# A change to a kernel

A Trainium2 kernel in Tile. Each change is traced through the code before it is run; then its result is given, and at the end why.

## The inputs

From the reference program:

~~~python
D_MODEL = 1024
BATCH = 1
SEQ = 256
DEPTH = 2
GRID_W = 64
CTX_LEN = 256
D_CONV = 512
CONV_K = 31
D_SSD = 512
SSD_HEADDIM = 64
SSD_HEADS = D_SSD // SSD_HEADDIM
SSD_GROUPS = 2
SSD_STATE = 128
SSD_CONV_K = 5
SSD_CHUNK = 128
D_BC = SSD_GROUPS * SSD_STATE
D_XBC = D_SSD + 2 * D_BC
D_MIX = D_CONV + D_SSD
D_IN = 2 * D_CONV + D_SSD + D_XBC + 2 * SSD_HEADS
MOE_GROUPS = 4
MOE_PER_GROUP = 4
N_EXPERTS = MOE_GROUPS * MOE_PER_GROUP
MOE_TOPK = 2
EXPERT_FF = 256
RMS_EPS = 1e-6
LN_EPS = 1e-5
DEPTH_2 = 4
CHUNK = 64
N_MIXERS = 3
EPS = 1e-6
N_FOX = (DEPTH_2 + 2) // 3
N_S5 = (DEPTH_2 + 1) // 3
N_POOL = DEPTH_2 // 3
FOX_HEADS = 16
FOX_HEAD_DIM = D_MODEL // FOX_HEADS
Q_BLOCK = 128
FOX_IN = 3 * D_MODEL + FOX_HEADS
FORGET_BIAS_CENTER = 3.0
S5_GROUP = 16
S5_GROUPS = D_MODEL // S5_GROUP
S5_STATE = 64
S5_DT_MIN = 1e-3
S5_DT_MAX = 1e-1
POOL_WINDOWS = (2, 4, 8, 16)
POOL_GROUPS = len(POOL_WINDOWS)
POOL_WIDTH = D_MODEL // POOL_GROUPS
F32 = jnp.float32
def setup_inputs(seed=0):
    out = dict(first_inputs(seed))
    for name, value in second_inputs(seed + 1).items():
        if name != "x":
            out[name + "_2"] = value
    return out
def setup_inputs(seed=0):
    import zlib
    import numpy as np
    out = dict(_drawn_inputs(seed))
    spreads = {}
    factors = {'g_mix': 3.019,
     'conv_ln_g': 5.606,
     'conv_ln_b': 5.427,
     'ssd_conv_b': 7.797,
     'd_skip': 64.0,
     'ssd_norm_g': 8.363,
     'b_router_group': 39.857,
     'b_router_expert': 27.828,
     's5_a_re_2': 64.0,
     's5_b_re_2': 2.92,
     's5_b_im_2': 2.849,
     's5_c_re_2': 2.9,
     's5_c_im_2': 2.858,
     'pool_b_2': 8.0,
     'g_ffn': 4.906,
     'conv_b': 2.727}
    for name, (base, spread) in spreads.items():
        noise = np.random.default_rng([zlib.crc32(name.encode()), seed]).standard_normal(out[name].shape)
        drawn = base * np.exp(spread * noise) if base else spread * noise
        out[name] = jnp.asarray(drawn.astype(out[name].dtype))
    for name, factor in factors.items():
        out[name] = (out[name] * factor).astype(out[name].dtype)
    return out
~~~

## The kernel

This version passes the check below. Parts that the changes do not touch are left out, as marked.

~~~python
from contextlib import ExitStack
import concourse.bass as bass
import concourse.tile as tile
from concourse import mybir
from concourse._compat import with_exitstack
F32 = mybir.dt.float32
F32R = mybir.dt.float32r
I32 = mybir.dt.int32
BF16 = mybir.dt.bfloat16
AF = mybir.ActivationFunctionType
ALU = mybir.AluOpType
AX = mybir.AxisListType
PSUM = bass.MemoryType.PSUM
P = 128
D = 1024
KC = D // P
T = 256
# ... lines 18 to 22 left out
N_EXP = 16
class Net:
    def __init__(self, ctx, tc, inp, out):
        self.ctx, self.tc, self.nc, self.i, self.out = ctx, tc, tc.nc, inp, out
        self.cp = ctx.enter_context(tc.tile_pool(name="consts", bufs=1))
# ... lines 28 to 30 left out
    def mm(self, out, a, b, start, stop):
        return self.nc.tensor.matmul(out, a, b, start=start, stop=stop, skip_group_check=True)
    def mm3(self, out, wh, wl, xh, xl, start, stop):
        self.mm(out, wh, xh, start, False)
        self.mm(out, wh, xl, False, False)
        self.mm(out, wl, xh, False, stop)
    def split(self, hi, lo, src, lo_eng=None):
        self.nc.scalar.activation(hi, src, AF.Copy)
        (lo_eng or self.nc.vector).tensor_tensor(lo, src, hi.bitcast(F32), op=ALU.subtract)
    def wpool(self, c, raw, w):
        self.wp = c.enter_context(self.tc.tile_pool(name="weights", bufs=1))
        self.wbufs = raw, w
    def raw(self, src, a, n):
        r = self.wp.tile([P, a, n], F32, name="raw", tag="raw", bufs=self.wbufs[0])
        self.nc.sync.dma_start(r, src)
        return r
    def piece(self, src, shape, lo_eng=None, pool=None):
        p, n = pool or (self.wp, self.wbufs[1])
        wh = p.tile([P] + shape, F32R, name="wh", tag="wh", bufs=n)
        wl = p.tile([P] + shape, F32R, name="wl", tag="wl", bufs=n)
        self.split(wh, wl, src, lo_eng)
        return wh, wl
# ... lines 53 to 93 left out
    def rstd(self, r, ps, n, eps=0):
        self.nc.scalar.activation(r, ps, AF.Sqrt, bias=self.eps[:, eps:eps + 1], scale=1.0 / n)
        self.nc.vector.reciprocal(r, r)
    def roots(self, after):
        with self.tc.issue_after(after.ins):
            self.nc.scalar.activation(self.root1, self.eps[:, 0:1], AF.Sqrt)
    def block1(self):
        nc, tc, i = self.nc, self.tc, self.i
        with ExitStack() as c1:
# ... lines 103 to 113 left out
            with tc.tile_pool(name="big", bufs=1) as self.big:
# ... lines 115 to 118 left out
            with tc.tile_pool(name="big1", bufs=1) as big:
# ... lines 120 to 129 left out
            self.b8p = self.ctx.enter_context(tc.tile_pool(name="b8", bufs=1, side="right"))
            self.moe1()
    def mixed(self, l):
        with ExitStack() as c2:
            self.tmp = c2.enter_context(self.tc.tile_pool(name="tmp", bufs=1))
            self.pm = c2.enter_context(self.tc.tile_pool(name="pm", bufs=8, space=PSUM))
# ... lines 136 to 159 left out
        with self.tc.high_priority(offset=-60):
# ... lines 161 to 164 left out
    def params(self, l):
        t = self.c1p.tile([P, VEC], F32, name=f"pv{l}")
        self.nc.sync.dma_start(t, self.i[f"vec{l}"][:, 0:VEC])
        r, at = {}, 0
# ... lines 169 to 175 left out
    def ada(self, l):
        nc, i = self.nc, self.i
        w = i["w_ada"][l].rearrange("(k p) n -> p k n", p=P)
        AD, A, rows = self.AD[l], self.A[l], self.adar
        def turn(b):
            pv = self.PV[l]
            pt = self.pm.tile([P, 4, P], F32, name="adat", tag=self.mmtag)
            for j in range(4):
                nc.tensor.transpose(pt[:, j], rows[:, j], self.ident)
            pt = pt.rearrange("p j (a r) -> p a j r", r=32)
            o = AD[:, 16 * b:16 * b + 16].rearrange("p (a j) s -> p a j s", j=4)
            for a in range(4):
                nc.vector.tensor_tensor(o[:, a], pt[:, a, :, 0:2], pv["b_ada"][:, 16 * b + 4 * a:16 * b + 4 * a + 4, None].to_broadcast([P, 4, 2]), op=ALU.add)
            if b != 1:
                n, at, gn = (0, 8, "g_mix") if b == 0 else (1, 32, "g_ffn")
                nc.vector.scalar_tensor_tensor(A[:, n], AD[:, at:at + 8], 1.0, pv[gn][:, :, None].to_broadcast([P, 8, 2]),
                                               op0=ALU.add, op1=ALU.mult)
# ... lines 193 to 261 left out
    def mixer(self, l):
        nc, i = self.nc, self.i
        last = l == 1
        NS = 1 if last else 2
        NX = T * NS
# ... lines 267 to 288 left out
        bc = lambda t: t[:, None, :].to_broadcast([P, 4, 16])
# ... lines 290 to 295 left out
        nc.vector.tensor_tensor(dta, dt, bc(a), op=ALU.mult)
        l0 = [True] + 17 * [False]
        def proj(r, n):
# ... lines 299 to 303 left out
            wh, wl = self.piece(r, [KC, P])
# ... lines 305 to 326 left out
        rows = self.decays(dta, NS)
# ... lines 328 to 359 left out
        ws, ps = {}, {}
# ... lines 361 to 470 left out
    def conv_norm(self, l, cz, NX):
        nc, pv = self.nc, self.PV[l]
        t = lambda n: self.tmp.tile([P, NX], F32, name=n, tag="t2", bufs=self.t2b)
        pm = self.pm.tile([P, NX], F32, name="mu", tag="mm")
# ... lines 475 to 477 left out
        nc.scalar.activation(mu, pm, AF.Copy, scale=1.0 / 512)
# ... lines 479 to 481 left out
        ps = self.pm.tile([P, NX], F32, name="ssq", tag="mm")
# ... lines 483 to 490 left out
        self.rstd(r, ps, 512, eps=1)
# ... lines 492 to 497 left out
    def decays(self, dta, NS):
        nc, tmp, pm = self.nc, self.tmp, self.pm
# ... lines 500 to 503 left out
        rows = []
        for s in range(NS):
# ... lines 506 to 508 left out
            rows.append(tmp.tile([P, 2, 2, P], F32R, name="rt", tag="rt", bufs=2))
# ... lines 510 to 535 left out
    def ssd(self, l, xbc, xdt, cz, dt, dta, rows, NS, ssq, conv, cnorm):
        nc, pv, tmp, pm = self.nc, self.PV[l], self.tmp, self.pm
# ... lines 538 to 540 left out
        st = self.b16("st", F32)
# ... lines 542 to 545 left out
        def states():
            pw = pm.tile([P, 2, 16], F32, name="pw", tag="mm")
            self.mm(pw[:, 0, 0:8], self.GT, dta[:, 2, 0:8], True, False)
            self.mm(pw[:, 0, 0:8], self.ones, dta[:, 3, 0:8], False, False)
            self.mm(pw[:, 1, 0:8], self.GT, dta[:, 3, 0:8], False, False)
            self.mm(pw[:, 0, 8:16], self.LT, dta[:, 2, 8:16], False, False)
            self.mm(pw[:, 1, 8:16], self.LT, dta[:, 3, 8:16], False, False)
            self.mm(pw[:, 1, 8:16], self.ones, dta[:, 2, 8:16], False, True)
            wst = tmp.tile([P, 2, 16], F32, name="wst")
            nc.scalar.activation(wst, pw, AF.Exp)
            nc.vector.tensor_tensor(wst, wst, dt[:, 2:4], op=ALU.mult)
            yield
            for j in (2, 3):
                pt = pm.tile([P, 512], F32, name="ptx", tag="mm")
                js = slice(j * P, j * P + P)
                for c in range(4):
                    nc.tensor.transpose(pt[:, c * P:c * P + P], xbc[:, c, js], self.ident)
                for d in range(2):
                    nc.vector.tensor_tensor(hd(xw[:, j - 2, d]), hd(pt), wst[:, j - 2, 8 * d:8 * d + 8, None].to_broadcast([P, 8, 64]), op=ALU.mult)
                pb = pm.tile([P, 2, P], F32, name="ptb", tag="mm")
                for g in range(2):
                    nc.tensor.transpose(pb[:, g], xbc[:, 4 + g, js], self.ident)
                nc.scalar.activation(bt[:, j - 2], pb, AF.Copy)
                yield
            for d in range(2):
                ph = pm.tile([P, 512], F32, name="ph", tag="mm")
                for g in range(2):
                    gs = slice(g * T, g * T + T)
                    for j in range(2):
                        self.mm(ph[:, gs], bt[:, j, g], xw[:, j, d, gs], j == 0 and g == 0, j == 1)
                nc.scalar.activation(h0[:, d], ph, AF.Copy)
                yield
        def finish(s, c):
            sl = slice(s * T, s * T + T)
            y = xbc[:, c, sl]
            done = nc.gpsimd.tensor_tensor(y, y, cz[:, 4 + c, sl], op=ALU.mult)
# ... lines 582 to 604 left out
        def head(n, s, c, e):
# ... lines 606 to 627 left out
            py = pm.tile([P, T], F32, name="py", tag="mm")
            for b, (j, d, cols_) in enumerate(((0, 0, slice(0, 2)), (1, 1, slice(2, 4)), (0, 1, 4), (1, 0, 5))):
                for q in range(2):
                    at = slice(b % 2 * P, b % 2 * P + P) if b > 1 else slice(0, T)
# ... lines 632 to 636 left out
        live, n, before = [], 0, states()
        todo = [(s, c, e) for s in reversed(range(NS)) for c in range(4) for e in range(2)]
        half = len(todo) // 2
        sums = []
        while todo or live or later:
            if todo:
                live.insert(0, head(n, *todo.pop(0)))
            live = [g for g in live if next(g, self) is not self]
# ... lines 645 to 664 left out
        for _ in cnorm:
# ... lines 666 to 681 left out
    def moe0(self, cap):
        nc, tc = self.nc, self.tc
        NS, NT, TC = 2, 2 * T, 4
        with ExitStack() as c2:
# ... lines 686 to 693 left out
            def rows(k, pt):
# ... lines 695 to 760 left out
            for e in range(N_EXP + 1):
                if e < N_EXP:
                    gh, gl = ahead
# ... lines 764 to 769 left out
                    _, sidx, wcol, _, _ = self.slot[e // 4]
# ... lines 771 to 798 left out
            for m in added(14):
# ... lines 800 to 802 left out
                done = self.mm(self.ssq, self.ones, sq, m == 0, m == KC - 1)
# ... lines 804 to 836 left out
    def moe1(self):
        nc, tc = self.nc, self.tc
        NT, TC, G, cap = T, 2, 4, 64
        with ExitStack() as c2, ExitStack() as c3:
# ... lines 841 to 847 left out
                def tile(shape, dt, name, tag=None, bufs=1):
                    tag = tag or name
                    if tag == "ph":
                        tag, bufs = "gu", 2
                    return (pa if tag in ("gu", "py") else pb).tile(shape, dt, name=name, tag=tag, bufs=bufs)
# ... lines 853 to 865 left out
            def rows(k, pt):
# ... lines 867 to 901 left out
            acc, ohts = [], []
            def added(p):
                wcol = self.slot[3][2][:, p % 2:p % 2 + 1]
                def part(m):
                    for q in range(2):
                        self.mm(acc[m], y[0][:, q, m * P:m * P + P], ohts[p % 2], p == 6 and q == 0 and m % 2 == 0, p == 7 and q == 1)
# ... lines 908 to 922 left out
            for p in range(N_EXP // 2 + 1):
                if p < N_EXP // 2:
                    g, n = divmod(p, 2)
                    if n == 0 and g < 3:
                        onehot()
                        gts.append(tmp.tile([P, KC, G * cap], F32, name="gt", tag="gt", bufs=2))
                    if p < 6:
                        _, sidx, wcol, _, _ = self.slot[g]
# ... lines 931 to 935 left out
                if p == 7:
                    c3.close()
                    pc = c2.enter_context(tc.tile_pool(name="pacc", bufs=1, space=PSUM))
                    banks = [pc.tile([P, 2, T], F32, name=f"acc{m}") for m in range(KC // 2)]
                    acc = [banks[m // 2][:, m % 2] for m in range(KC)]
# ... lines 941 to 959 left out
    def ahead(self, srcs):
        nc = self.nc
        n, have, two = [0], [], [None]
        def load(src):
# ... lines 964 to 974 left out
            else:
                h = a // 2
                rs = [self.wp.tile([P, h, c], F32, name=t, tag=t, bufs=self.wbufs[1]) for t in ("wh", "wl")]
# ... lines 978 to 987 left out
        for _ in range(12):
# ... lines 989 to 1021 left out
        py = pe.tile([P, 2, 512], F32, name="py", bufs=1)
# ... lines 1023 to 1029 left out
    def tail(self, acc, part, tmp, pe):
        nc, V = self.nc, self.V
# ... lines 1032 to 1049 left out
        nc.scalar.activation(r, self.rs1, AF.Copy, scale=EPS)
# ... lines 1051 to 1058 left out
        self.nc.scalar.activation(h, src, AF.Copy, scale=wcol)
# ... lines 1060 to 1069 left out
    def gathered(self, t, o, cap, pe):
        nc = self.nc
        gh, gl = o[:, 0], o[:, 1]
# ... lines 1073 to 1080 left out
    def expert(self, xh, xl, n, ws, tmp, pe, put, rare=None, early=None, ahead=False):
        nc = self.nc
        def part(w, shape, src):
            if rare is None:
                return self.piece(src, shape)
            r, h, l = (t.rearrange("p (a b) -> p a b", b=shape[-1]) if len(shape) > 1 else t for t in rare)
            nc.sync.dma_start(r, w)
            self.split(h, l, r)
            return h, l
        bank = dict(tag="px", bufs=self.pxb) if rare else {}
        gu = pe.tile([P, 2, 256], F32, name="gu", **(bank or dict(tag="gu", bufs=2)))
        rs, ready = early or [None, None], {}
        half = lambda q, b: part(ws[q][:, 4 * b:4 * b + 4], [4, 256], None if rare else rs[q][:, 4 * b:4 * b + 4])
        for q in range(2):
            if rare is None and rs[q] is None:
                rs[q] = self.raw(ws[q], KC, 256)
            for b in range(2):
                wh, wl = ready.pop((q, b), None) or half(q, b)
# ... lines 1099 to 1119 left out
        py = pe.tile([P, 2, 512], F32, name="py", bufs=1)
        for q in range(2):
            qs = slice(512 * q, 512 * q + 512)
            wh, wl = part(ws[2][:, :, qs], [2, 512], None if rare else rd[:, :, qs])
# ... lines 1124 to 1128 left out
    def spare(self, t, ws):
        rs = [t[:, q] for q in range(2)]
# ... lines 1131 to 1153 left out
    def routed(self, l, NS, f, rows, tmp, pr, nf, xs):
# ... lines 1155 to 1162 left out
        def each(k, xh, xl):
# ... lines 1164 to 1170 left out
        self.mod = self.modulated(l, 1, NS, f, each, xs)
        pl = self.turned(pl, 20, TC, pr, tmp, "ph")
        lg = tmp.tile([P, TC, 20], F32, name="lg")
        nc.vector.tensor_tensor(lg, pl[:, :, 0:20], br[:, None, :].to_broadcast([P, TC, 20]), op=ALU.add)
        nc.vector.tensor_tensor(lg, lg, pl[:, :, 20:40], op=ALU.add)
        return lg
    def route(self, TC, lg, tmp, pr):
# ... lines 1178 to 1181 left out
        b16 = lambda t: t[:, :, :, None].to_broadcast([P, TC, 4, 4])
        tt = lambda o, a, b, op: nc.vector.tensor_tensor(o, a, b, op=op)
# ... lines 1184 to 1186 left out
        rest = t16("p2")
        nc.vector.scalar_tensor_tensor(rest, o1, -1e30, e, op0=ALU.mult, op1=ALU.add)
        _, o2 = self.first_max(rest, "u", tmp, [TC, 4, 4])
        top, sel, kk, comb = t16("s4"), t16("sel"), t16("kk"), t16("comb")
# ... lines 1191 to 1201 left out
        tt(kk, o2, b16(og), ALU.mult)
        todo = [1]
        def weights():
            if not todo:
                return
            todo.pop()
            ge, gs = t4("ge"), tmp.tile([P, TC], F32, name="gs")
            tt(ge, g, gm[:, :, None].to_broadcast([P, TC, 4]), ALU.subtract)
# ... lines 1210 to 1213 left out
            tt(ee, e, b16(m1), ALU.subtract)
# ... lines 1215 to 1222 left out
            tt(es, es, gs[:, :, None].to_broadcast([P, TC, 4]), ALU.mult)
            tt(comb, ee, b16(es), ALU.mult)
        return place, f16(comb), f16(kk), weights
    def slots(self, cap, TC, r, tmp, pr, pairs=False):
        nc = self.nc
        place, comb, kk, weights = r
        FAR = 1 << 20
        G = N_EXP // 4
# ... lines 1231 to 1235 left out
        nc.gpsimd.tensor_copy(c[:, :, :, 1], ip[:, :, None].to_broadcast([P, TC, N_EXP]))
# ... lines 1237 to 1242 left out
        nc.vector.tensor_copy(c[:, :, :, 3], kk)
        self.slot = []
        for g in range(4):
# ... lines 1246 to 1248 left out
            for j in range(TC):
                nc.vector.tensor_tensor(ohr[:, j], place[:, j, gs, None].to_broadcast([P, G, cap]),
                                        slf[:, None, :cap].to_broadcast([P, G, cap]), op=ALU.is_equal)
            if TC == 2:
                nc.scalar.activation(oh, ohr, AF.Copy)
# ... lines 1254 to 1268 left out
            at = None
            if g == 3:
                at = t("at")
                nc.vector.tensor_tensor(at, row, far, op=ALU.add)
            nc.vector.scalar_tensor_tensor(row, row, 2.0, v[:, :, 3], op0=ALU.mult, op1=ALU.add)
            nc.vector.tensor_tensor(sidx, row, far, op=ALU.add)
            self.slot.append((gidx, sidx, wcol, ohr, at))
            if g == 0:
                yield
                weights()
                rest = tmp.tile([P, TC, N_EXP], F32, name="rest", tag="t2", bufs=self.t2b)
                nc.vector.tensor_copy(c[:, :, :, 4], comb)
                nc.vector.tensor_tensor(rest, comb, c[:, :, :, 4], op=ALU.subtract)
                nc.vector.tensor_copy(c[:, :, :, 5], rest)
                nc.vector.tensor_tensor(rest, rest, c[:, :, :, 5], op=ALU.subtract)
                nc.vector.tensor_copy(c[:, :, :, 6], rest)
# ... lines 1285 to 1302 left out
    def homeless(self, cap, TC, r, tmp):
        nc = self.nc
        place, comb, kk, _ = r
# ... lines 1306 to 1311 left out
        nc.vector.tensor_tensor(r, kk, row[:, :, None].to_broadcast([P, TC, N_EXP]), op=ALU.add)
# ... lines 1313 to 1318 left out
    def block2(self):
        nc, tc, i = self.nc, self.tc, self.i
        with ExitStack() as c1:
            self.tmp = c1.enter_context(tc.tile_pool(name="tmp2", bufs=1))
            def banks(n=8):
                self.nbank = n
                return tc.tile_pool(name="pm2", bufs=1, space=PSUM, reuse_waits="tile")
            with banks() as self.pm:
                with tc.high_priority(offset=-400):
                    self.enter2()
                with tc.tile_pool(name="s5p", bufs=1) as self.sp:
                    steps = self.s5_setup()
                    def aside(n=3):
                        with tc.high_priority(offset=-100):
                            for _ in range(n):
                                next(steps, None)
                    self.fox(0, self.V["ffn"][0], aside)
                    aside(1000)
# ... lines 1337 to 1344 stand in the diff
                self.ffn(2, self.V["mix"][3])
                self.fox(1, self.V["ffn"][3])
                self.last()
    def bank(self, shape, dt=F32):
        return self.pm.tile(shape, dt, name="mm", tag="mm", bufs=self.nbank)
    def acc(self):
        b = [self.bank([P, 2, T]) for _ in range(KC // 2)]
        return [b[m // 2][:, m % 2] for m in range(KC)]
    def b8(self, name, dt=F32R):
        return self.b8p.tile([P, KC, T], dt, name=name, tag="b8", bufs=4)
    def setup2(self):
        nc, i = self.nc, self.i
        o = self.cp.tile([P, 106], F32, name="cols")
        nc.sync.dma_start(o, i["vec2"])
        self.V = dict(mix=[o[:, 8 * q:8 * q + 8] for q in range(4)], ffn=[o[:, 32 + 8 * q:40 + 8 * q] for q in range(4)],
                      final=o[:, 64:72], g1=o[:, 72:80], d=o[:, 80:88], pb=o[:, 88:96], ps=o[:, 96:104])
        self.V["gg"] = self.cp.tile([P, KC], F32, name="gg")
        nc.vector.tensor_tensor(self.V["gg"], self.V["g1"], self.V["mix"][0], op=ALU.mult)
        self.bf = o[0:16, 104:106]
    def enter2(self):
        nc = self.nc
        for k in range(KC):
            x = self.x[:, k]
            nc.scalar.activation(x, x, AF.Copy, scale=self.V["g1"][:, k:k + 1])
            nc.gpsimd.tensor_tensor(x, x, self.rs1, op=ALU.mult)
    def rstd2(self, ps):
        r = self.tmp.tile([P, T], F32, name="rstd", tag="rstd", bufs=2)
# ... lines 1372 to 1388 stand in the diff
            nc.gpsimd.tensor_tensor(sq, sq, self.sq, op=ALU.add)
        if k == KC - 1:
            self.sq = self.sq, sq
        else:
# ... lines 1393 to 1406 stand in the diff
        n = wd.shape[1]
        gh, gl = self.gh, self.gl
# ... lines 1409 to 1415 stand in the diff
                    self.ffn_down(acc, m, *q)
            for m in range(KC):
                for q in left[-1:] if m < first else left:
                    self.ffn_down(acc, m, *q)
                nc.vector.tensor_tensor(self.x[:, m], self.x[:, m], acc[m], op=ALU.add)
                self.prep(m)
                if each:
                    each(m)
            if not each:
                self.prep_end()
    def ffn_body(self, fp, w, wd, n, acc, gh, gl, lag, aside):
        nc = self.nc
        downs = []
        for c in range(n // 2):
            r = [self.raw(w[:, :, q * n * P + 256 * c:q * n * P + 256 * c + 256], KC, 256) for q in range(2)]
            rd = self.raw(wd[:, 2 * c:2 * c + 2], 2, D)
            for s in range(2):
                f = 2 * c + s
                gu = self.bank([P, 2, T])
                for q in range(2):
                    with self.tc.high_priority(offset=60 if f == 0 and q == 0 else 0):
                        wh, wl = self.piece(r[q][:, :, s * P:s * P + P], [KC, P])
                    for k in range(KC):
                        self.mm3(gu[:, q], wh[:, k], wl[:, k], gh[:, k], gl[:, k], k == 0 and q == 0, k == KC - 1)
                        if k == 3:
                            rs = self.norm()
                t = fp.tile([P, 2, T], F32, name="ft", tag="ft", bufs=2)
                nc.vector.tensor_tensor(t, gu, rs[:, None, :].to_broadcast([P, 2, T]), op=ALU.mult)
# ... lines 1444 to 1446 left out
                ah = fp.tile([P, T], F32R, name="fh", tag="fh", bufs=lag)
                al = fp.tile([P, T], F32R, name="fl", tag="fl", bufs=lag)
                self.split(ah, al, a)
                if downs and f <= n - lag:
                    q = downs.pop(0)
                    for m in range(KC):
                        self.ffn_down(acc, m, *q)
                downs.append((f, n - 1, *self.piece(rd[:, s], [D], pool=(fp, lag)), ah, al))
                if aside:
                    aside()
        if self.layer in (1, 3):
            self.roots(silu)
        return downs
    def ffn_down(self, acc, m, f, last, dh, dl, ah, al):
        ms = slice(m * P, m * P + P)
        self.mm3(acc[m], dh[:, ms], dl[:, ms], ah, al, f == 0 and m % 2 == 0, f == last)
    def linear(self, ws, src_h, src_l, emit, rest, plan=((0, 0, 7), (1, 0, 7), None, (2, 0, 3), None, (2, 3, 7)), pool=None):
        nw = len(ws)
        raws, open_ = [None] * nw, {}
        def part(c, k0, k1):
            m, q = divmod(c, nw)
            if c not in open_:
                if m % 2 == 0:
                    raws[q] = self.raw(ws[q][:, :, m * P:m * P + 256], KC, 256)
                open_[c] = [*self.piece(raws[q][:, :, m % 2 * P:m % 2 * P + P], [KC, P], pool=pool and c == 3 and (pool, 1)), self.bank([P, T])]
            wh, wl, ps = open_[c]
            for k in range(k0, k1):
                self.mm3(ps, wh[:, k], wl[:, k], src_h[:, k], src_l[:, k], k == 0, k == KC - 1)
        rest = iter(rest)
        for p in plan:
            if p is None:
                next(rest, None)
            else:
                part(*p)
        for _ in rest:
            pass
        for m in range(ws[0].shape[2] // P):
            for c in range(nw * m, nw * m + nw):
                part(c, 7 if c < (4 if pool else 3) else 0, KC)
            emit(m, [open_.pop(nw * m + q)[2] for q in range(nw)])
    def fox(self, j, gnext, aside=None):
        with self.tc.tile_pool(name="fox", bufs=1) as fp:
            oh, ol, rest = self.fox_body(j, fp, aside or (lambda: None))
            self.prep_begin(gnext)
            def emit(m, ps):
                self.nc.vector.tensor_tensor(self.x[:, m], self.x[:, m], ps[0], op=ALU.add)
                self.prep(m)
            self.linear([self.i["fox_w_out_2"][j].rearrange("(k p) n -> p k n", p=P)], oh, ol, emit, rest)
            self.prep_end()
    def fox_body(self, j, fp, aside):
        nc, i = self.nc, self.i
        w = i["fox_w_in_2"][j].rearrange("(k p) n -> p k n", p=P)
        gh, gl = self.gh, self.gl
        t = lambda n, shape, bufs=2, dt=F32: fp.tile(shape, dt, name=n, tag="fox_" + n, bufs=bufs)
        wfh, wfl = self.piece(self.raw(i["fox_f"][:, j].rearrange("p (k n) -> p k n", k=KC), KC, 16), [KC, 16])
        pf = self.bank([16, T])
        for k in range(KC):
            self.mm3(pf, wfh[:, k], wfl[:, k], gh[:, k], gl[:, k], k == 0, k == KC - 1)
        rs = self.norm()
        f = t("f", [16, T], 1)
        nc.vector.tensor_tensor(f, pf, rs[0:16], op=ALU.mult)
# ... lines 1508 to 1510 left out
        nc.vector.tensor_tensor_scan(negc, self.ones[0:16, 0:1].to_broadcast([16, T]), f, 0.0, ALU.mult, ALU.add)
        c48 = t("c48", [P, 3, P], 1, F32R)
        nc.vector.memset(c48.bitcast(F32), 0.0)
        for q, at in ((0, 0), (1, 0), (2, P)):
            nc.vector.tensor_copy(c48[0:16, q], negc[:, at:at + P])
            nc.vector.tensor_tensor(c48[32:48, q], negc[:, at:at + P], c48[0:16, q].bitcast(F32), op=ALU.subtract)
        v = t("v", [P, 2, D], 1)
        for b in range(4):
            r = self.raw(w[:, :, 2 * D + 256 * b:2 * D + 256 * b + 256], KC, 256)
            pv = self.bank([P, 2, 256])
            for h in range(2):
                wh, wl = self.piece(r[:, 4 * h:4 * h + 4], [4, 256])
                aside()
                for kk in range(4):
                    k = 4 * h + kk
                    for q in range(2):
                        qs = slice(q * P, q * P + P)
                        self.mm(pv[:, q], gh[:, k, qs], wh[:, kk], k == 0 and q == 0, False)
                        self.mm(pv[:, q], gh[:, k, qs], wl[:, kk], False, False)
                        self.mm(pv[:, q], gl[:, k, qs], wh[:, kk], False, k == KC - 1)
            if b == 0:
                rcol = t("rcol", [P, 2], 1)
                pr = self.bank([P, 2, P])
                for q in range(2):
                    nc.tensor.transpose(pr[:, q], rs[:, q * P:q * P + P], self.ident)
                nc.vector.tensor_copy(rcol, pr[:, :, 0])
            for q in range(2):
                nc.scalar.activation(v[:, q, 256 * b:256 * b + 256], pv[:, q], AF.Copy, scale=rcol[:, q:q + 1])
        oh, ol = self.b8("oh"), self.b8("ol")
        pend = iter(())
        for a in range(4):
            rq = self.raw(w[:, :, 256 * a:256 * a + 256], KC, 256)
            rk = self.raw(w[:, :, D + 256 * a:D + 256 * a + 256], KC, 256)
            for b in range(2):
                qk = t("qk", [P, 2, T])
                for q, (raw, sc) in enumerate(((rq, 0.125), (rk, 1.0))):
                    wh, wl = self.piece(raw[:, :, b * P:b * P + P], [KC, P])
                    aside()
                    ps = self.bank([P, T])
                    for k in range(KC):
                        self.mm3(ps, wh[:, k], wl[:, k], gh[:, k], gl[:, k], k == 0, k == KC - 1)
                    nc.vector.scalar_tensor_tensor(qk[:, q], ps, sc, rs, op0=ALU.mult, op1=ALU.mult)
# ... lines 1553 to 1558 left out
    def heads(self, c, qk, v, c48, oh, ol, t):
        nc = self.nc
        ps = []
        Ls = [self.bank([P, 3, P]) for _ in range(2)]
        for e in range(2):
            h = 2 * c + e
            self.mm(Ls[e], self.pick[:, h:h + 1].to_broadcast([P, P]), c48, True, False)
# ... lines 1566 to 1635 left out
    def pool_layer(self, ffn, g, gnext):
        with self.tc.tile_pool(name="cnt", bufs=1) as ct:
            steps = self.bands(ct)
            xh, xl = (ct.tile([P, 2, D], F32R, name=n) for n in ("pxh", "pxl"))
            def each(m):
# ... lines 1641 to 1647 left out
            with self.tc.tile_pool(name="pool", bufs=1) as fp:
                self.pool_body(g, gnext, fp, xh, xl)
    def pool_body(self, g, gnext, fp, xh, xl):
        nc, i, x = self.nc, self.i, self.x
        t = lambda n, shape, bufs=2, dt=F32: fp.tile(shape, dt, name=n, tag="pl_" + n, bufs=bufs)
        wp = i["pool_w_2"][0]
        ps = self.bank([P, 2])
# ... lines 1655 to 1660 left out
        for j in range(2):
            ts = slice(0, P + 16) if j == 0 else slice(P, T)
            rest = slice(P + 16, T) if j == 0 else slice(0, P)
# ... lines 1664 to 1669 left out
        def window(gi):
# ... lines 1671 to 1680 left out
            raw = self.raw(wp[gi].rearrange("(k p) n -> p k n", p=P), 2, 256)
            return dh, dl, *self.piece(raw, [2, 256])
        ahead = [window(0)]
        for gi in range(4):
            if gi + 1 < 4:
                ahead.append(window(gi + 1))
            dh, dl, wh, wl = ahead.pop(0)
            for q in range(2):
                m = 2 * gi + q
                ps = self.bank([P, T])
                for k in range(2):
                    ms = slice(q * P, q * P + P)
                    self.mm3(ps, wh[:, k, ms], wl[:, k, ms], dh[:, k], dl[:, k], k == 0, k == 1)
                nc.vector.scalar_tensor_tensor(x[:, m], ps, self.V["ps"][:, m:m + 1], x[:, m], op0=ALU.mult, op1=ALU.add)
                self.prep(m)
        self.prep_end()
    def s5_setup(self):
        nc, i = self.nc, self.i
        v = nc.vector
        NS = 32
        sp = self.sp
        arena, at = sp.tile([P, 4096], F32, name="s5a"), [0]
        def take(*shape):
# ... lines 1704 to 1706 left out
            o = arena[:, at[0]:at[0] + n]
            at[0] += n
# ... lines 1709 to 1714 left out
        zi, thl, k1 = tt(), tt(), tt()
        nc.scalar.activation(dt, dt, AF.Exp)
        self.s5r = self.cp.tile([P, NS], F32, name="s5r")
# ... lines 1718 to 1721 left out
        v.tensor_tensor(self.s5r, r, r, op=ALU.mult)
        v.tensor_tensor(zi, ai, dt, op=ALU.mult)
        yield from self.reduce(zi, k1)
# ... lines 1725 to 1727 left out
        v.tensor_tensor(thl, th, thh, op=ALU.subtract)
        it = sp.tile([P, 16], I32, name="it16")
        nc.gpsimd.iota(it, pattern=[[1, 16]], base=0, channel_multiplier=0)
        n16 = sp.tile([P, 16], F32, name="n16")
        v.tensor_copy(n16, it)
        cs = sp.tile([P, 2, 2, NS, 16], F32, name="s5cs")
        ang, lo, kk = big(), big(), big()
        yield
        for q in range(2):
            if q:
                v.tensor_scalar(n16, n16, 16.0, None, op0=ALU.mult)
            nb = n16[:, None, :].to_broadcast([P, NS, 16])
            bc = lambda t: t[:, :, None].to_broadcast([P, NS, 16])
            v.tensor_tensor(ang, bc(thh), nb, op=ALU.mult)
            yield
            yield from self.reduce(ang, kk)
            v.tensor_tensor(lo, bc(thl), nb, op=ALU.mult)
# ... lines 1745 to 1747 left out
            yield from self.cos_sin(cs[:, q, 0], cs[:, q, 1], ang, kk)
        yield
        lr, li, den, t1, fr, fi, gr, gi = (tt() for _ in range(8))
# ... lines 1751 to 1762 left out
        v.tensor_tensor(fi, fi, t1, op=ALU.subtract)
        v.tensor_tensor(fi, fi, den, op=ALU.mult)
        yield
        for o, a, b, op in ((gr, fr, fi, ALU.subtract), (gi, fi, fr, ALU.add)):
# ... lines 1767 to 1771 left out
        for q in range(2):
            b = big()
            nc.sync.dma_start(b, i["s5_v"][:, 96 + 512 * q:608 + 512 * q].rearrange("p (s c) -> p s c", c=16))
            bm.append(b)
# ... lines 1776 to 1778 left out
        fb = lambda t: t[:, :, None].to_broadcast([P, NS, 16])
        pads = [take(KC, P), sp.tile([P, KC, P], F32, name="pad2")]
        ct = sp.tile([P, 2, KC, P], F32, name="s5ct")
        mat = lambda: sp.tile([P, KC, P], F32, name="s5m", tag="s5m", bufs=2)
        def store(t, q):
            self.tc.keep_in_program_order(nc.gpsimd.dma_start(self.bcd.rearrange("m p q n -> q p m n")[q], t))
        def turned(dst, pad, scale):
            for m in range(0, KC, 4):
                ps = self.bank([P, 4, P])
                for b in range(4):
                    nc.tensor.transpose(ps[:, b], pad[:, m + b], self.ident)
                nc.scalar.activation(dst[:, m:m + 4], ps, AF.Copy, scale=scale)
# ... lines 1791 to 1799 left out
        def placed(q):
            p4 = pads[q].rearrange("p m (s e c) -> p (m s) e c", s=4, e=2)
            for e in range(2):
                es = slice(64 * e, 64 * e + 64)
                v.tensor_tensor(p4[es, :, e], ang[es], lo[es], op=ALU.add if q else ALU.subtract)
# ... lines 1805 to 1813 left out
        ps = self.bank([P, KC, 32])
# ... lines 1815 to 1821 left out
        for a in range(4):
            r = slice(32 * a, 32 * a + 32)
            nc.scalar.activation(cb[r, :, r], ps[r], AF.Copy)
# ... lines 1825 to 1836 left out
        lam = lambda t: t[:, :, None].to_broadcast([P, NS, 32])
        for q, op in enumerate((ALU.add, ALU.subtract)):
            b = mat()
            v.tensor_tensor(c4(b), c4(ct[:, q]), lam(lr), op=ALU.mult)
            yield
            u = pads[q]
            v.tensor_tensor(c4(u), c4(ct[:, 1 - q]), lam(li), op=ALU.mult)
            yield
            v.tensor_tensor(b, b, u, op=op)
            store(b, 6 + q)
            yield
    def s5_table(self, sp, su):
        nc = self.nc
# ... lines 1850 to 1858 stand in the diff
        for s in range(NS):
            if s % 8 == 0:
                cs = su.tile([P, 4, 8, 16], F32, name="cs8", tag="cs8", bufs=2)
                for q in range(4):
                    keep(g.dma_start(cs[:, q], csd[:, q, s:s + 8]))
            a = lambda q: cs[:, 2 + q, s % 8, :, None].to_broadcast([P, 16, 8])
            b = lambda q: cs[:, q, s % 8, None, 0:16:2].to_broadcast([P, 16, 8])
            o = lambda q: self.tab[:, s, q].rearrange("p (a b) -> p a b", a=16)
            u = su.tile([P, 16, 8], F32, name="tabu", tag="tabu", bufs=1)
            tt(u, a(1), b(1), op=ALU.mult)
            tt(o(0), a(0), b(0), op=ALU.mult)
            tt(o(0), o(0), u, op=ALU.subtract)
            u = su.tile([P, 16, 8], F32, name="tabu", tag="tabu", bufs=1)
# ... lines 1872 to 1874 left out
    def reduce(self, x, k):
# ... lines 1876 to 1878 left out
        v.tensor_scalar(k, k, magic, None, op0=ALU.subtract)
        yield
        for c in (6.28125, 0.0019340515136718750, 1.2556659146e-06):
            v.scalar_tensor_tensor(x, k, -c, x, op0=ALU.mult, op1=ALU.add)
            yield
    def cos_sin(self, c, s, x, a):
        nc, v = self.nc, self.nc.vector
        pi = 3.141592653589793
        yield from self.reduce(x, a)
        v.tensor_scalar(x, x, 3.1415925, -3.1415925, op0=ALU.min, op1=ALU.max)
        nc.scalar.activation(a, x, AF.Abs)
        yield
        v.tensor_scalar(a, a, -1.0, pi / 2, op0=ALU.mult, op1=ALU.add)
        yield
        nc.scalar.activation(s, x, AF.Sin)
        nc.scalar.activation(c, a, AF.Sin)
# ... lines 1895 to 1906 stand in the diff
            for j in range(2):
                for q in range(2):
                    for a in range(4):
                        self.mm(bu[:, a, q], bc[strip(a), 2 * j + q], u[strip(a), j], j == 0 and q == 0, j == 1)
            bu = bu[:, :, 0:2].rearrange("p a q t -> p q a t")
            tab = self.tab[:, 4 * m:4 * m + 4].rearrange("p a q t -> p q a t")
            A, B, Z = t("A", four), t("B", four), t("Z", four, 1)
            nc.vector.tensor_tensor(A, bu, tab, op=ALU.mult)
# ... lines 1915 to 1924 stand in the diff
            yield
            y = self.bank([P, 2, P])
            for a in range(4):
                self.mm(y[strip(a), 0], bc[:, 8, strip(a)], u[:, 0], True, False)
            for n, (v, q, odd, even) in enumerate(((A, 0, 4, 6), (A, 1, 9, 10), (B, 0, 5, 7), (B, 1, 5, 7))):
                for a in range(4):
# ... lines 1931 to 1975 stand in the diff
        out = []
        def each(m):
            y = self.tmp.tile([P, T], F32, name="finy", tag="rstd", bufs=2)
            nc.scalar.activation(y, self.x[:, m], AF.Copy, scale=self.V["final"][:, m:m + 1])
            if m % 4 == 0:
                out.append([self.bank([P, 4, P]) for _ in range(2)])
            for j in range(2):
                nc.tensor.transpose(out[m // 4][j][:, m % 4], y[:, j * P:j * P + P], self.ident)
        self.ffn(3, None, each=each)
        ps = self.bank([P, 2])
        for j in range(2):
            for q in range(2):
                self.mm(ps[:, j:j + 1], self.sq[q][:, j * P:j * P + P], self.ones[:, 0:1], j == 0 and q == 0, j == 1 and q == 1)
        r = self.tmp.tile([P, 2], F32, name="rcol")
        self.rstd(r, ps, D)
        o = self.b8("fin", F32).rearrange("p k t -> p (k t)").rearrange("p (j h n) -> p j h n", j=2, h=2)
        dst = self.out.rearrange("a (j p) (h n) -> j p (a h) n", p=P, h=2)
        for j in range(2):
            for h in range(2):
                ps = out[h][j].rearrange("p a b -> p (a b)")
                if h:
                    nc.scalar.activation(o[:, j, h], ps, AF.Copy, scale=r[:, j:j + 1])
# ... lines 1998 to 2005 left out
def layout(inputs):
# ... lines 2007 to 2012 left out
    for n in ("x", "ctx"):
        new[n] = a.pop(n)[0].reshape(T, KC, P).transpose(2, 1, 0)
    c = np.concatenate([a.pop("c").ravel(), a.pop("c_ctx")])
    w = {n: a.pop(n) for n in ("b_ada", "g_mix", "g_ffn", "conv_b", "conv_ln_g", "conv_ln_b", "ssd_conv_b", "ssd_norm_g",
                               "conv_w", "ssd_conv_w", "d_skip", "dt_bias", "a_log", "b_router_group", "b_router_expert",
                               "w_router_group", "w_router_expert")}
    for l in range(2):
        v = [col(c)] + [col(w[n][l]) for n in ("b_ada", "g_mix", "g_ffn", "conv_b", "conv_ln_g", "conv_ln_b", "ssd_conv_b",
                                               "ssd_norm_g", "conv_w", "ssd_conv_w")]
        v.append(col(np.repeat(w["d_skip"][l], 64)))
        v += [wide(w[n][l]) for n in ("dt_bias", "a_log", "b_router_group", "b_router_expert")]
        v.append(chunks(a["w_in"][l, :, 2560:2576]))
        v.append(chunks(np.concatenate([w["w_router_group"][l], w["w_router_expert"][l]], axis=1)))
        new[f"vec{l}"] = np.concatenate(v, axis=1)
    new["vec2"] = np.concatenate([col(a.pop(n)) for n in ("mix_norm_g_2", "ffn_norm_g_2", "final_norm_g_2", "g_final", "s5_d_2",
                                                          "pool_b_2", "pool_scale_2")]
                                 + [np.pad(a.pop("fox_b_f_2").T, ((0, P - 16), (0, 0)))], axis=1)
    new["fox_f"] = np.stack([chunks(m[:, 3 * D:]) for m in a["fox_w_in_2"]], axis=1)
    two = lambda v: v.reshape(32, 2, 64, -1).transpose(1, 2, 0, 3).reshape(P, -1)
    new["s5_v"] = np.concatenate([two(a.pop(n)) for n in ("s5_a_re_2", "s5_a_im_2")]
                                 + [two(np.repeat(a.pop("s5_log_dt_2")[0], 64))]
                                 + [two(a.pop(n)) for n in ("s5_b_re_2", "s5_b_im_2")], axis=1)
    cm = np.zeros((4, 2, 16, 2, KC, 2, 64), dtype=a["s5_c_re_2"].dtype)
    for q, n in enumerate(("s5_c_re_2", "s5_c_im_2")):
        v = a.pop(n)[0].reshape(KC, 4, 2, 16, 64)
# ... lines 2038 to 2042 left out
def kernel(**inputs):
# ... lines 2044 to 2050 left out
    out = nc.dram_tensor("out", (1, T, D), F32, kind="ExternalOutput").ap()
# ... lines 2052 to 2055 left out
~~~

## The check

Each version is built for the chip and then run in the instruction-level simulator with its race detector on. The run must end, and the outputs must be finite and agree with the reference within bounds. A version can fail by a data race, a semaphore race, a deadlock, NaN or inf, wrong values, a read of memory that it has not written, or a refusal by the build. The simulator fills memory that was never written with NaN and refuses most reads of bytes that still belong to an earlier tile. Tile gives a tile its slot at its first write; tiles of one tag take their slots in the order in which the code first writes them, while other ready work may be reordered; a deadlock over slots is found when the kernel is built.

## Change 1, to the kernel above

~~~diff
--- before.py
+++ after.py
@@ -1337,8 +1337,8 @@
             with tc.tile_pool(name="s5c", bufs=1) as sp:
                 with banks() as self.pm, tc.tile_pool(name="s5u", bufs=1) as su:
                     self.s5_table(sp, su)
-                    self.ffn(0, self.V["mix"][1])
-                with banks(4) as self.pm, tc.tile_pool(name="s5t", bufs=1) as st:
+                    self.ffn(0, self.V["mix"][1], whole=True)
+                with banks(1) as self.pm, tc.tile_pool(name="s5t", bufs=1) as st:
                     self.s5(st, self.V["ffn"][1])
             with banks() as self.pm:
                 self.pool_layer(lambda each, aside: self.ffn(1, None, each=each, aside=aside), self.V["mix"][2], self.V["ffn"][2])
@@ -1372,17 +1372,18 @@
         self.nc.scalar.activation(r, ps, AF.Sqrt, bias=self.eps[:, 0:1], scale=1.0 / D)
         self.nc.vector.reciprocal(r, r)
         return r
-    def prep_begin(self, g):
+    def prep_begin(self, g, whole=False):
         self.g = g
         if g is not None:
-            self.gh, self.gl = self.b8("gh"), self.b8("gl")
+            self.gh, self.gl = (self.b8("gf", F32), None) if whole else (self.b8("gh"), self.b8("gl"))
     def prep(self, k):
         nc = self.nc
         x = self.x[:, k]
         if self.g is not None:
             s = self.g[:, k:k + 1]
             nc.scalar.activation(self.gh[:, k], x, AF.Copy, scale=s)
-            nc.vector.scalar_tensor_tensor(self.gl[:, k], x, s, self.gh[:, k].bitcast(F32), op0=ALU.mult, op1=ALU.subtract)
+            if self.gl is not None:
+                nc.vector.scalar_tensor_tensor(self.gl[:, k], x, s, self.gh[:, k].bitcast(F32), op0=ALU.mult, op1=ALU.subtract)
         sq = self.tmp.tile([P, T], F32, name="sq", tag="sq", bufs=3)
         nc.scalar.activation(sq, x, AF.Square)
         if 0 < k < KC - 1:
@@ -1393,14 +1394,14 @@
             self.sq = sq
     def prep_end(self):
         self.rs = None
-    def norm(self):
+    def norm(self, bank=None):
         if self.rs is None:
-            ps = self.bank([P, T])
+            ps = bank() if bank else self.bank([P, T])
             for q in range(2):
                 self.mm(ps, self.ones, self.sq[q], q == 0, q == 1)
             self.rs = self.rstd2(ps)
         return self.rs
-    def ffn(self, l, gnext, lag=3, each=None, aside=None):
+    def ffn(self, l, gnext, lag=3, each=None, aside=None, whole=False):
         nc, i = self.nc, self.i
         w = i["ffn_w_gate_up_2"][l].rearrange("(k p) n -> p k n", p=P)
         wd = i["ffn_w_down_2"][l].rearrange("(f p) n -> p f n", p=P)
@@ -1409,7 +1410,7 @@
         acc, self.layer = self.acc(), l
         with self.tc.tile_pool(name="ffn", bufs=1) as fp:
             left = self.ffn_body(fp, w, wd, n, acc, gh, gl, lag, aside)
-            self.prep_begin(gnext)
+            self.prep_begin(gnext, whole)
             first = 2 if lag > 2 else 5
             for m in range(first):
                 for q in left[:-1]:
@@ -1850,9 +1851,9 @@
         NS = 32
         csd = self.csd.rearrange("p (a s c) -> p a s c", a=4, s=NS)
         self.tab = sp.tile([P, NS, 2, P], F32, name="s5tab")
-        self.rtab = sp.tile([P, NS, P], F32, name="s5rt")
-        nc.scalar.activation(self.rtab, self.s5r[:, :, None].to_broadcast([P, NS, P]), AF.Copy)
-        nc.gpsimd.memset(self.rtab[:, :, 0:1], 0.0)
+        self.rtab = [sp.tile([P, 4, P], F32, name=f"s5rt{q}") for q in range(2)]
+        for r in self.rtab:
+            nc.gpsimd.memset(r[:, :, 0:1], 0.0)
         keep = self.tc.keep_in_program_order
         g = nc.gpsimd
         tt = lambda *a, **k: keep(g.tensor_tensor(*a, **k))
@@ -1895,12 +1896,16 @@
     def s5(self, st, gnext):
         nc, i = self.nc, self.i
         w = i["s5_w_in_2"][0].rearrange("(k p) n -> p k n", p=P)
+        wg = i["s5_w_glu_2"][0].rearrange("(k p) n -> p k n", p=P)
         t = lambda n, shape, bufs=2, dt=F32: st.tile(shape, dt, name=n, tag="s5_" + n, bufs=bufs)
         yh, yl = self.b8("yh"), self.b8("yl")
-        us, bcs, live = {}, {}, []
+        us, bcs, ys, live = {}, {}, {}, []
         halves = lambda a: a.rearrange("p (k j) -> p j k", j=2)
         strip = lambda a: slice(32 * a, 32 * a + 32)
         four = [P, 2, 4, P]
+        NA = 3
+        accs = lambda: self.pm.tile([P, 2, T], F32, name="acc", tag="acc", bufs=NA)
+        sums, rows = [], {}
         def states(m):
             bc, u = bcs[m], us[m]
             bu = self.pm.tile([P, 4, 4, P], F32, name="bu", tag="bu", bufs=1)
@@ -1915,10 +1920,12 @@
             nc.vector.tensor_tensor(B, bu, tab[:, ::-1], op=ALU.mult)
             nc.gpsimd.tensor_tensor(Z[:, 0], A[:, 0], A[:, 1], op=ALU.add)
             nc.gpsimd.tensor_tensor(Z[:, 1], B[:, 1], B[:, 0], op=ALU.subtract)
+            r = self.rtab[m % 2]
+            nc.scalar.activation(r[:, :, 1:], self.s5r[:, 4 * m:4 * m + 4, None].to_broadcast([P, 4, P - 1]), AF.Copy)
             yield
             for q in range(2):
                 z = Z[:, q].rearrange("p a t -> p (a t)")
-                nc.vector.tensor_tensor_scan(z, self.rtab[:, 4 * m:4 * m + 4].rearrange("p a t -> p (a t)"), z, 0.0, ALU.mult, ALU.add)
+                nc.vector.tensor_tensor_scan(z, r.rearrange("p a t -> p (a t)"), z, 0.0, ALU.mult, ALU.add)
             A, B = t("A", four), t("B", four)
             nc.vector.tensor_tensor(A, Z, tab, op=ALU.mult)
             nc.vector.tensor_tensor(B, Z, tab[:, ::-1], op=ALU.mult)
@@ -1931,45 +1938,86 @@
                     self.mm(y[strip(a), 1], bc[:, odd, strip(a)], v[:, q, a], False, n == 3)
                 for a in range(4):
                     self.mm(y[strip(a), 0, 1:], bc[:, even, strip(a)], v[:, q, a, 0:P - 1], False, n == 3)
-            yy = t("yy", [P, T])
+            yy = ys[m] = t("yy", [P, T])
             nc.vector.scalar_tensor_tensor(halves(yy), u, self.V["d"][:, m:m + 1], y, op0=ALU.mult, op1=ALU.add)
             nc.scalar.activation(yy, yy, AF.Gelu_apprx_tanh)
-            self.split(yh[:, m], yl[:, m], yy)
         def turn(*new):
             live[:] = [g for g in [*live, *new] if next(g, self) is not self]
+        def summed(k):
+            y = ys.pop(k)
+            self.split(yh[:, k], yl[:, k], y)
+            if not sums:
+                sums.extend(accs() for _ in range(NA))
+            for m in range(NA):
+                for q in range(2):
+                    self.mm(sums[m][:, q], rows[k // 2][:, k % 2, q, m * P:m * P + P], y, k == 0 and q == 0, k == KC - 1)
+        def emit(m, ps):
+            g = t("g", [P, T])
+            done = nc.scalar.activation(g, ps[:, 1], AF.Sigmoid)
+            if m == KC - 1:
+                self.roots(done)
+            nc.vector.tensor_tensor(g, ps[:, 0], g, op=ALU.mult)
+            nc.vector.tensor_tensor(self.x[:, m], self.x[:, m], g, op=ALU.add)
+            self.prep(m)
         raw = None
         for m in range(KC):
             if m % 2 == 0:
                 raw = self.raw(w[:, :, P * m:P * m + 256], KC, 256)
-            wh, wl = self.piece(raw[:, :, m % 2 * P:m % 2 * P + P], [KC, P])
+                r = rows[m // 2] = self.wp.tile([P, 2, 2, NA * P], F32, name="raw", tag="raw", bufs=self.wbufs[0])
+                for kk in range(2):
+                    nc.sync.dma_start(r[:, kk], wg[:, m + kk].rearrange("p (q n) -> p q n", q=2)[:, :, 0:NA * P])
             us[m] = t("u", [P, 2, P], 4)
-            bcs[m] = t("bc", [P, 11, P], 3)
+            bcs[m] = t("bc", [P, 11, P], 4)
             nc.sync.dma_start(bcs[m][:, 0:9], self.bcd[m])
             for q in range(2):
                 nc.scalar.activation(bcs[m][:, 9 + q], bcs[m][:, 4 + 2 * q], AF.Copy, scale=-1.0)
+            if m:
+                turn(states(m - 1))
+            if m > 3:
+                summed(m - 4)
             ps = self.bank([P, T])
             for k in range(KC):
-                self.mm3(ps, wh[:, k], wl[:, k], self.gh[:, k], self.gl[:, k], k == 0, k == KC - 1)
+                self.mm(ps, raw[:, k, m % 2 * P:m % 2 * P + P], self.gh[:, k], k == 0, k == KC - 1)
                 if k == 3:
-                    rs = self.norm()
+                    rs = self.norm(lambda: accs()[:, 0])
             nc.vector.tensor_tensor(us[m], halves(ps), halves(rs), op=ALU.mult)
-            if m:
-                turn(states(m - 1))
-        wg = i["s5_w_glu_2"][0].rearrange("(k p) n -> p k n", p=P)
-        def rest():
-            yield turn(states(KC - 1))
-            while live:
-                yield turn()
-        def emit(m, ps):
-            g = t("g", [P, T])
-            done = nc.scalar.activation(g, ps[1], AF.Sigmoid)
-            if m == KC - 1:
-                self.roots(done)
-            nc.vector.tensor_tensor(g, ps[0], g, op=ALU.mult)
-            nc.vector.tensor_tensor(self.x[:, m], self.x[:, m], g, op=ALU.add)
-            self.prep(m)
+        raws, open_, banks = {}, {}, []
+        def part(c, k0, k1):
+            m, q = divmod(c, 2)
+            if c not in open_:
+                if m % 2 == 0:
+                    at = q * D + (NA + m) * P
+                    n = min(256, D - (NA + m) * P)
+                    raws[q] = self.raw(wg[:, :, at:at + n], KC, n)
+                if c == 0:
+                    b = self.pm.tile([P, 4, 2, T], F32, name="bu", tag="bu", bufs=1)
+                    banks.extend(b[:, a] for a in range(4))
+                if c == 8:
+                    banks.append(accs())
+                open_[c] = self.piece(raws[q][:, :, m % 2 * P:m % 2 * P + P], [KC, P])
+            wh, wl = open_[c]
+            for k in range(k0, k1):
+                self.mm3(banks[m][:, q], wh[:, k], wl[:, k], yh[:, k], yl[:, k], k == 0 and q == 0, k == KC - 1)
         self.prep_begin(gnext)
-        self.linear([wg[:, :, q * D:q * D + D] for q in range(2)], yh, yl, emit, rest(), (None, (0, 0, 5), None, (1, 0, 5), (2, 0, 5), (0, 5, 6), (1, 5, 6), None, (2, 5, 6), (0, 6, 7), (1, 6, 7), (2, 6, 7)))
+        turn(states(KC - 1))
+        summed(4)
+        for c in range(3):
+            part(c, 0, 5)
+        turn()
+        summed(5)
+        for c in range(3):
+            part(c, 5, 6)
+        turn()
+        summed(6)
+        for c in range(3):
+            part(c, 6, 7)
+        summed(7)
+        for m in range(NA):
+            emit(m, sums[m])
+        for c in range(2 * (KC - NA)):
+            part(c, 7 if c < 3 else 0, KC)
+            if c % 2:
+                emit(NA + c // 2, banks[c // 2])
         self.prep_end()
     def last(self):
         nc = self.nc
~~~

### Trace

1. Inventory, in diff order.
 - block2: `ffn(0, ..., whole=True)`; the s5 pool becomes `banks(1)`.
 - `prep_begin`/`prep`: one F32 tile `gf` (tag b8) replaces `gh`/`gl`, with `gl` None.
 - `norm(bank)`: can take its bank from a callable. `ffn` passes `whole` on.
 - `s5_table`: `rtab` [P,32,128] becomes two [P,4,128] tiles, with column 0 memset.
 - `s5` setup: `ys`, `rows`, `sums`, and tag acc with 3 bufs.
 - `states`: fills `r[:, :, 1:]`, scans with `r`, and stores `ys[m]`.
 - Loop: `rows` tiles in tag raw, bc bufs 4, `turn` moved before the projection, `summed(m - 4)`, and an unsplit projection.
 - Tail: `part` replaces `linear`, using the bu bank group plus one acc.

2. PSUM space. `mm` has 1 buffer of 1 bank. `bu` [P,4,4,P] F32 is 2048*4 = 8192 B, so 4 banks. `acc` [P,2,T] is 2048 B, times 3 gives 3 banks. The total is 8 of 8, which fits exactly. The tail tile [P,4,2,T] under tag bu is also 8192 B, and each `b[:, a]` is exactly one bank.

3. Who reads `self.gl` while it is None? `ffn` takes local `gh, gl` before `prep_begin`. `prep` guards with `if self.gl is not None`. The s5 projection reads only `self.gh`. `prep_begin(gnext)` in s5 uses the default `whole=False` and makes both tiles again before the pool layer. Nothing printed reads None.

4. b8 slots (4). `gf` is live until the projection at m=7. `yh` and `yl` are first written in `summed(0)`, at m=4. The next `gh` and `gl` are first written in `emit(0)`, after the loop: `gh` takes the fourth slot and `gl` the one that `gf` left. The old ffn operands end with `ffn_body`. No cycle arises.

5. Generator timing. `states` has three stages: bu/A/B/Z, then scan, then y/yy. `states(m-1)` starts at trip m. At m=3 the turn runs stage 3 of `states(0)`, stage 2 of 1 and stage 1 of 2. So `ys[0]` exists from m=3, and `summed(0)` runs at m=4. At m=7, `ys[4]` is made and `summed(3)` runs. After the loop, `turn(states(7))` makes `ys[5]`, then `summed(4)`; the next turn makes `ys[6]`, then `summed(5)`; the next makes `ys[7]`, then `summed(6)` and `summed(7)`. Every `ys.pop(k)` finds its key.

6. Slots of the s5 tags.
 - yy, 2 bufs: writing `ys[m-3]` needs `ys[m-5]` released. `summed(m-5)` ran one trip earlier, so two are live.
 - bc, 4 bufs: `bcs[m]` is written before the turn that still reads `bcs[m-3]`, so four are live. `bcs[m-4]` had its last read at trip m-1. Four suffices.
 - u, 4 bufs: `us[m]` is written after that turn, when m-2, m-1 and m are live.

7. Does a single mm bank deadlock? Order of first writes at trip m: `y` of `states(m-3)`, then `ps(m)`. `y` is freed by the `scalar_tensor_tensor` into yy; `ps` by the multiply into `us[m]`. At m=0 that multiply needs `rs`, whose bank comes from `accs()`, not mm, so `ps(0)` does not block itself. The statistic's inputs `self.sq` come from ffn. In the tail, only y(5), y(6) and y(7) use mm.

8. acc slots. The norm tile is the first; `rstd2` reads it out. `sums` at m=4 takes two free banks plus that released one. `accs()` at c=8 is a fifth tile; `emit(0..2)` are already issued and free the sums. The norm tile is requested once, because `self.rs` is then cached.

9. Raw slots. `rows` is 2*2*384*4 = 6144 B against `raw` 8*256*4 = 8192 B, so the slot size does not grow. `rows[0]` is read until `summed(1)` at m=5. At m=4, rows0, rows1, raw2 and rows2 are wanted: four. The value of `wbufs[0]` is left out. With three, would it lock? rows2 would wait for `summed(1)`, which needs `ys[1]`, bc1, rows0 and sums, none of which needs rows2; ready work may be scheduled past the blocked load. `ffn_body` holds three itself. No cycle shows in the printed lines.

10. has_written on sums. `k == 0 and q == 0` starts the bank for each m. The Trainium skill's PSUM page says such a start clears the bits of the whole bank, and a write without it overwrites where bits are clear. So q=1, k=0 overwrites, then both accumulate to k=7. The same holds in the tail: c=0 (q=0) precedes c=1 in bank 0; c=2 precedes c=3 in bank 1. c=8 starts the fifth bank. All groups cover 128 partitions.

11. Indices. `wg[:, m + kk]` is [P,2048], viewed as [P,2,1024] and cut to 0:384: output chunks 0..2 of both halves. Tail: `at = q*D + (3+m)*128`; m=0 gives 384, width 256; m=2 gives 640, width 256; m=4 gives 896, `min(256, 128)` = 128, and its piece reads `0:P`. c=2 reads `raws[0][..., 128:256]`, chunk 4, and c=3 the same of `raws[1]`. Emission is 0,1,2, then 3..7, so `prep` sees k in order and `self.sq` ends as a pair. k coverage of c=0..2 is 0-5, 5-6, 6-7, 7-8; `yh[:, 0:5]` is ready after `summed(4)`.

12. bu reuse. The tail tile waits for the readers of the last bu, A and B in stage 1 of `states(7)`, issued in the preceding turn. wh/wl: three pieces are open, as `linear`'s plan had; the fourth opens after c=0 ends.

13. rtab. Is column 0 lost? The copy writes only `r[:, :, 1:]` with a [P,4,127] broadcast from `s5r`, held in `cp`. Column 0 stays 0 from the memset, so the scan resets at each of the four segments. `states(m+2)` rewrites the tile after the scan of m, traced one turn earlier; Tile tracks that write after read.

14. Operands and precision. The projection pairs F32 `raw` with F32 `gf`; sums pairs F32 `rows` with F32 `yy`. Both are fp32 with 256 columns, like `self.ones` with `sq`. Unsplit fp32 should be no coarser than the three-term split. `yy` is written through `halves`, so its plain view is in time order, as `split` used it.

15. SBUF. In s5c `rtab` shrinks from 16384 to 4096 B. bc grows by 11*128*4 = 5632 B, and g and yy are unchanged. Net less.

16. Weighing. No printed access lacks a writer, order or slot. The riskiest new piece is the lone mm bank together with acc; `self.norm(lambda: accs()[:, 0])` closes it. What remains is the unseen `wbufs[0]`. The forecast is a pass.

Verdict before the run: it passes the check (chance of passing: 84 in 100).

### Result

The version passed the check.

## Why change 1 passed

A near version deadlocked:

~~~text
DeadlockException: Deadlock detected!
Tile raw_12850 (needed by I-12851, InstDMACopy from kernel.py::1968) is waiting for a slot of tag 'raw' (without tag= or offset=, a tile's tag is its name) of pool 'weights' (bufs=5); all of that tag's slots are held by raw_12645, raw_12647, raw_12711, raw_12713, raw_12848.
Tile mm_12660 (needed by I-12661, InstMatmult from kernel.py::32) is waiting for a slot of tag 'mm' (without tag= or offset=, a tile's tag is its name) of pool 'pm2' (bufs=1); all of that tag's slots are held by mm_12655.
[cut]
~~~

From that version to this one:

~~~diff
--- before.py
+++ after.py
@@ -1395,7 +1395,7 @@
     def prep_end(self):
         self.rs = None
-    def norm(self):
+    def norm(self, bank=None):
         if self.rs is None:
-            ps = self.bank([P, T])
+            ps = bank() if bank else self.bank([P, T])
             for q in range(2):
                 self.mm(ps, self.ones, self.sq[q], q == 0, q == 1)
@@ -1980,5 +1980,5 @@
                 self.mm(ps, raw[:, k, m % 2 * P:m % 2 * P + P], self.gh[:, k], k == 0, k == KC - 1)
                 if k == 3:
-                    rs = self.norm()
+                    rs = self.norm(lambda: accs()[:, 0])
             nc.vector.tensor_tensor(us[m], halves(ps), halves(rs), op=ALU.mult)
         raws, open_, banks = {}, {}, []
~~~

`banks(1)` gives tag `mm` one slot. In trip m=0 of `s5`, `ps = self.bank([P, T])` takes it, and at `k == 3`, with that group half done, `norm` needs a bank for its sum of squares. The slot is freed only after `halves(ps), halves(rs)` are multiplied into `us[m]`, and that multiply needs `rs`.

The near version called `self.norm()`, whose `ps = self.bank([P, T])` asked for tag `mm` again. The message fits: `mm_12660`, needed by an `InstMatmult`, waits while `mm_12655` holds the only slot of `pm2` (`bufs=1`); their numbers lie between those of the first two pairs of `raw` tiles and leave room for exactly the four matmuls of k = 0 to 3, so they are the `norm` bank and `ps` of m=0. The full `raw` tag is likely the backlog: two tiles each at m=0 and m=2 and one at m=4 make five, and the sixth waits for readers behind the blocked trip.

Here `rs = self.norm(lambda: accs()[:, 0])` takes tag `acc`, whose `NA` = 3 slots are all free at m=0. `rstd2` reads the tile out, so it is released before `sums` needs three at m=4, and `self.rs` is cached afterwards. Banks: 1 `mm` + 4 `bu` + 3 `acc` = 8. Later `mm` tiles chain: in the turn `y` is read out into `yy`, then `ps` into `us[m]`. The deciding rule, from the message and the code, is that a slot cannot be held by a tile whose release needs another slot of the same one-slot tag.

On a chip. No chip run of this version is shown, and a pass in the simulator leaves that open.

The trace in hindsight. The forecast was right. Step 7 decided it: the multiply that frees `ps` needs `rs`, and the bank for `rs` comes from `accs()`. Step 8 closes the other side, four `acc` requests before c=8 with the first released. Step 9 rested on the left-out `wbufs[0]` and argued from three slots; the message prints `bufs=5` for tag `raw`, against four wanted at m=4, and the pass settles that doubt. Step 14's claim on unsplit fp32 precision was a judgement without a count; the pass settles it for this check's inputs only. The space in step 15 was summed only for the changed tiles, and the build accepted the whole.

To carry over. When a PSUM tag is cut to one slot, list every tile of that tag requested while another is open, helpers such as `norm` called in mid-group included, and check that the open tile's release does not need the new one.
